# A change to a kernel

A Trainium2 kernel in raw Bass. Each change is traced through the code before it is run; then its result is given, and at the end why.

## The inputs

From the reference program:

~~~python
D_MODEL = 1024
BATCH = 1
SEQ = 256
DEPTH = 1
SSM_HEADS = 16
SSM_HEAD_DIM = 64
SSM_WIDTH = SSM_HEADS * SSM_HEAD_DIM
SSM_GROUPS = 2
SSM_STATE = 128
CONV_WIDTH = 4
CHUNK = 128
CONV_DIM = SSM_WIDTH + 2 * SSM_GROUPS * SSM_STATE
ATT_HEADS = 16
ATT_HEAD_DIM = 64
ATT_WIDTH = ATT_HEADS * ATT_HEAD_DIM
Q_BLOCK = 128
MIX_WIDTH = SSM_WIDTH + ATT_WIDTH
D_FF = 4 * D_MODEL
SPLITS = [SSM_WIDTH,
          SSM_WIDTH + CONV_DIM,
          SSM_WIDTH + CONV_DIM + SSM_HEADS,
          SSM_WIDTH + CONV_DIM + SSM_HEADS + ATT_WIDTH,
          SSM_WIDTH + CONV_DIM + SSM_HEADS + 2 * ATT_WIDTH,
          SSM_WIDTH + CONV_DIM + SSM_HEADS + 3 * ATT_WIDTH]
IN_COLS = SPLITS[-1] + ATT_HEADS
DEEPNORM_ALPHA = (2.0 * DEPTH) ** 0.25
DEEPNORM_BETA = (8.0 * DEPTH) ** -0.25
LN_EPS = 1e-5
RMS_EPS = 1e-5
DEPTH_2 = 2
N_MIXERS = 4
N_MEM = 256
EPS = 1e-6
NEG = -1e30
D_FF_2 = ((8 * D_MODEL // 3 + 255) // 256) * 256
POOL_WINDOWS = (2, 4, 8, 16)
NSA_HEADS = 16
def setup_inputs(seed=0):
    out = dict(first_inputs(seed))
    for name, value in second_inputs(seed + 1).items():
        if name != "x":
            out[name + "_2"] = value
    return out
def setup_inputs(seed=0):
    import zlib
    import numpy as np
    out = dict(_drawn_inputs(seed))
    spreads = {}
    factors = {'b_ada': 3.237,
     'conv_b': 8.0,
     'ssm_norm_w': 3.103,
     'attn_norm_w': 3.121,
     'ln1_b': 5.349,
     'ln2_b': 5.633,
     'ffn1_norm_2': 5.324,
     'mix_norm_2': 3.997,
     'xattn_norm_2': 8.0,
     'mem_norm_2': 8.0,
     'ffn2_norm_2': 6.377,
     'pool_b_2': 3.204,
     'nsa_cmp_pos_2': 2.68,
     'final_norm_2': 2.804}
    for name, (base, spread) in spreads.items():
        noise = np.random.default_rng([zlib.crc32(name.encode()), seed]).standard_normal(out[name].shape)
        drawn = base * np.exp(spread * noise) if base else spread * noise
        out[name] = __import__('jax').numpy.asarray(drawn.astype(out[name].dtype))
    for name, factor in factors.items():
        out[name] = (out[name] * factor).astype(out[name].dtype)
    return out
~~~

## The kernel

This version passes the check below. Parts that the changes do not touch are left out, as marked.

~~~python
from contextlib import ExitStack
import concourse.bass as bass
from concourse import mybir
F32 = mybir.dt.float32
F32R = mybir.dt.float32r
ACT = mybir.ActivationFunctionType
ALU = mybir.AluOpType
AX = mybir.AxisListType
P = 128
S = 256
D = 1024
KC = D // P
# ... lines 13 to 22 left out
RING = 4
SLOT = 2048
# ... lines 25 to 36 left out
_FFN = lambda l, f: [(f"f{f}in{l}", HID2, SLOT), (f"f{f}out{l}", 16, 11 * P)]
_XMEM = lambda l: [(f"xk{l}", 4, SLOT), (f"xv{l}", 4, SLOT)]
_PIECES = {"xk1a": ("xk1", 0), "xk1b": ("xk1", 1), "xk1c": ("xk1", 2)}
_XATTN = lambda l: [(f"xq{l}", 4, SLOT), (f"xo{l}", 4, SLOT)]
STAGES = (_XMEM(0) + [("dtf", 1, 256), ("xbc", 6, SLOT), ("z", 4, SLOT), ("q", 4, SLOT),
                      ("k", 4, SLOT), ("v", 4, SLOT), ("wouta", 4, SLOT), ("woutb", 4, SLOT),
                      ("xk1a", 1, SLOT), ("ffin", 16, SLOT), ("ffout", 16, SLOT), ("xk1b", 1, SLOT)]
          + _FFN(0, 1) + [("pool", 1, SLOT)] + _XATTN(0) + _FFN(0, 2)
          + _FFN(1, 1) + [("nq", 4, SLOT), ("nkc", 1, SLOT), ("nvs", 1, SLOT),
                          ("nvc", 1, SLOT), ("nvw", 1, SLOT), ("cmpk", 2, SLOT),
                          ("nks", 1, SLOT), ("ng", 1, 384), ("nkw", 1, SLOT),
                          ("cmpv", 2, SLOT), ("xk1c", 2, SLOT), ("xv1", 4, SLOT), ("no", 4, SLOT)] + _XATTN(1) + _FFN(1, 2))
MOD_SLOTS, MOD_FIRST, MOD_LATE = 24, 8, 20
_FAMILIES = {
    "att": ([("fox", 32), ("xa0", 8), ("nsw", 64), ("xa1", 8)],
            {k: None for k in ("qk", "l", "p", "tp", "pt", "pv")} | {"o": 4}),
    "res": ([("wout", 1), ("ln1", 1), ("ffout", 1), ("ln2", 1), ("f1out0", 1), ("pool", 1), ("xo0", 1),
             ("f2out0", 1), ("f1out1", 1), ("no", 1), ("xo1", 1), ("f2out1", 1)],
            {"hi": 8, "lo": 8, "sq": 8, "acc": 8, "mean": 1, "root": 1}),
    "norm": ([("wout", 1), ("ffout", 1)],
             {"xsum": 5, "shift": 1, "cent": 8, "sq8": 8, "qsum": 6, "s1": 1, "mu": 1, "s2": 1, "m": 2, "var": 1,
              "c2": 8, "dev": 1, "rt": 1, "rb": 1, "xn": 8, "ax": 1}),
    "ffn": ([("ffin", 16), ("f1in0", 22), ("f2in0", 22), ("f1in1", 22), ("f2in1", 22)],
            {k: None for k in ("sg", "h", "hi", "lo")}),
    "tok": ([("mem", 1), ("dtf", 1), ("ln2", 1), ("end", 1)], {"rt": 1, "rb": 1}),
    "start": ([("h0mod", 1), ("kT", 1), ("memN", 1)], {"done": 1}),
    "first": ([("mem0", 8), ("w0", 3)], {"hi": None, "lo": None}),
    "pool": ([("consts", 1), ("pad", 1), ("late", 1), ("band", 1)], {"set": 1}),
    "tokens": ([("xv0", 2), ("v", 2)], {"bank": None}),
    "mix": ([("ssmt", 1), ("foxt", 1), ("xa0t", 1), ("nsat", 1), ("xa1t", 1)],
            {"y": 1, "tr": 4, "hi": 8, "lo": 8}),
}
_ODD = {("wout", "hi"): 0, ("wout", "lo"): 0, ("wout", "sq"): 0,
        ("wout", "acc"): 0, ("wout", "mean"): 0, ("wout", "root"): 0,
        ("ffout", "acc"): 0, ("ffout", "mean"): 0, ("ffout", "root"): 0,
        ("ln1", "sq"): 0, ("ln1", "acc"): 0, ("ln1", "mean"): 0, ("ln1", "root"): 0,
        ("ffout", "hi"): 0, ("ffout", "lo"): 0, ("ffout", "sq"): 0, ("ffin", "sg"): 0,
        ("f2out1", "hi"): 0, ("f2out1", "lo"): 0,
        ("f1out1", "mean"): 2, ("f1out1", "root"): 2,
        ("nsw", "o"): 8, ("foxt", "y"): 2, ("xa0t", "y"): 0, ("nsat", "y"): 0, ("xa1t", "y"): 0}
SHARED = {}
for _fam, (_steps, _kinds) in _FAMILIES.items():
    for _kind, _each in _kinds.items():
        _before = 0
# ... lines 81 to 86 stand in the diff
        self.source, self.first = _PIECES.get(name, (name, 0))
def plan():
    out, n, j = {}, 0, 0
    for name, slots, size in STAGES:
        out[name] = Stage(name, slots, size, n, j)
        n += slots
        if name not in ("pool", "xk1a", "xk1b"):
            j += slots // 2 if name[:3] == "cmp" or name[0] == "f" and "out" in name else slots
    return out
def build(nc, w, xT_d, memT_d, par_d, rows_d, cond_d, out_d):
    st = plan()
    split_order = [(s, k) for s in st.values() for k in range(s.slots)]
    mem_kv = nc.dram_tensor("mem_kv", (2, P, KC * S), F32).ap()
    mem_k1 = nc.dram_tensor("mem_k1", (2, P, 2 * S), F32).ap()
    ctx = ExitStack()
    with ctx:
        def sb(name, shape, dt=F32, stack=ctx):
            return stack.enter_context(nc.sbuf_tensor(name, shape, dt))
        def sem(name):
            return ctx.enter_context(nc.semaphore(name))
        with ExitStack() as a:
            raw = [sb(f"raw{b}", [P, SLOT], F32, a) for b in range(RING)]
        w_lo = [sb(f"w_lo{b}", [P, SLOT], F32R) for b in range(RING)]
        w_hi = [sb(f"w_hi{b}", [P, SLOT], F32R) for b in range(RING)]
        X = sb("X", [P, KC, S])
        sb("ahead_of_x", [P, 240])
        x_hi = sb("x_hi", [P, KC, S], F32R)
        x_lo = sb("x_lo", [P, KC, S], F32R)
        sb("behind_x", [P, 152])
        memN = sb("memN", [P, KC, S])
        par = sb("par", [P, NPAR])
        rows = sb("rows", [P, 64])
        ident = sb("ident", [P, P])
        U = sb("U", [P, P])
        SG = sb("SG", [P, S])
        mask = sb("mask", [P, S])
        ones_d = sb("ones_d", [P, P])
        ones = sb("ones", [P, P])
        zero = sb("zero", [P, 1])
        early = sb("early", [P, 1])
        eps1 = sb("eps1", [P, 1])
        eps2 = sb("eps2", [P, 1])
        mod = sb("mod", [P, 48])
        mod1 = sb("mod1", [P, 48])
# ... lines 131 to 149 left out
        tok = {n: sb("tok_" + n, [P, 2, 32]) for n in ("v", "mag", "e", "den", "y", "y2", "poly", "sp")}
# ... lines 151 to 160 left out
        def place(name, shape, dt, kib):
            with ExitStack() as a:
                if kib:
                    sb(f"pad_{name}", [P, int(kib * 256)], F32, a)
                return sb(name, shape, dt, a)
# ... lines 166 to 189 left out
        mod_w = [place(f"mod_w{k}", [P, SLOT], F32, kib) for k, kib in enumerate((8, 40, 0, 32))]
        mod_w2 = [place(f"mod_x{k}", [P, SLOT], F32, kib) for k, kib in enumerate((8, 40))]
        mod_w3 = [place(f"mod_y{k}", [P, SLOT], F32, kib) for k, kib in enumerate((24, 56))]
        mh = place("mh", [P, KC, S], F32R, 48)
        ml = place("ml", [P, KC, S], F32R, 56)
        V0 = place("V0", [P, 2, D], F32, 16)
        xc = place("xc", [P, 2, D], F32, 48)
        Y = place("Y", [P, 2, D], F32, 56)
        BT = place("BT", [P, 2, P], F32, 72)
        xce = place("xce", [P, D], F32, 68)
        CB = place("CB", [P, 4, P], F32, 78)
        qT = place("qT", [P, KC, S], F32, 16)
        qz = [place(f"qz{b}", [P, KC, S], F32, (16, 64)[b]) for b in range(2)]
        kT = place("kT", [P, KC, S], F32, 24)
        V = place("V", [P, 2, D], F32, 48)
        ks = place("ks", [P, 2, G_KV, S], F32, 24)
        kw = place("kw", [P, 2, G_KV, S], F32, 32)
        kz = [place(f"kz{b}", [P, KC, S], F32, (24, 56)[b]) for b in range(2)]
        vs = place("vs", [P, 2, 256], F32, 48)
        vw = place("vw", [P, 2, 256], F32, 50)
        Z = place("Z", [P, G_KV, S], F32, 52)
        bk = place("bk", [P, CMP_J, G_KV, NCMP], F32, 56)
        bk_hi = [place(f"bk_hi{b}", [P, CMP_J, 60], F32R, 60 + 8 * b) for b in range(2)]
        bk_lo = [place(f"bk_lo{b}", [P, CMP_J, 60], F32R, 64 + 8 * b) for b in range(2)]
        Xk = place("Xk", [P, KC, S], F32, 40)
        Xv = place("Xv", [P, 2, D], F32, 8)
        LC = place("LC", [P, 2, H * NCMP], F32, 52)
        HX = place("HX", [P, 2, HB], F32, 54)
        VB = place("VB", [P, 512], F32, 56)
        GH = [place(f"GH{b}", [GB, 256], F32, 58 + b) for b in range(2)]
        UT = place("UT", [P, 2, D], F32, 22)
        m1h = [place(f"m1h{k}", [P, KC, S], F32R, 72) for k in range(2)]
        m1l[0] = place("m1l0", [P, KC, S], F32R, 16)
        m1f[0] = place("m1f0", [P, KC, S], F32, 16)
        k1 = [place(f"k1{k}", [P, 2, S], F32, (48, 60)[k]) for k in range(2)]
        band = place("band", [P, 4, 3 * P], F32, 54)
        arena = sb("arena", [P, 80 * 256])
        def pb(name):
            return ctx.enter_context(nc.psum_tensor(name, [P, 512], F32))
        G = [pb(f"G{b}") for b in range(2)]
        L = [pb(f"L{b}") for b in range(2)]
        T = [pb(f"T{b}") for b in range(2)]
        O = [pb(f"O{b}") for b in range(2)]
        pool_bank = T + O
        turn_bank = T + L
        mix_bank = G + [L[1], L[0]]
        sems = {}
        def q(name):
            key = SHARED[name][0] if name in SHARED else name.replace(".", "_")
# ... lines 239 to 244 stand in the diff
        s_hi = sem("s_hi")
        s_lo = sem("s_lo")
        s_mm = sem("s_mm")
        s_ev = [sem(f"s_ev{b}") for b in range(2)]
        s_in = sem("s_in")
        s_par = sem("s_par")
        s_rows = sem("s_rows")
        s_spill = sem("s_spill")
        s_back = sem("s_back")
        s_out = sem("s_out")
        def mod_buffer(k):
            if k < MOD_FIRST:
                return mod_w[k % 4], (k % 4, 16 * (k // 4 + 1))
            if k >= MOD_LATE:
                k -= MOD_LATE
                return mod_w3[k % 2], (6 + k % 2, 16 * (k // 2 + 1))
            k -= MOD_FIRST
            return mod_w2[k % 2], (4 + k % 2, 16 * (k // 2 + 1))
        beside_slots = {"fox": [("wouta", 0), ("wouta", 1), ("wouta", 2)],
                        "nsw": [("xv1", 0), ("xv1", 1), ("xv1", 2)]}
        beside_steps = {"fox": 2 * H, "nsw": 4 * H}
        beside_ahead = {"fox": AHEAD, "nsw": 1}
        beside_done = {"fox": 0, "nsw": 7}
        def turn_starts(attention_name):
            count = len(beside_slots[attention_name])
            return [beside_steps[attention_name] * k // count for k in range(count + 1)]
        def turn_of(attention_name, step):
            starts = turn_starts(attention_name)
            for turn in range(len(starts) - 1):
                if starts[turn] <= step < starts[turn + 1]:
                    return turn, step - starts[turn], starts[turn + 1] - starts[turn]
            return None, 0, 0
        def quarters(attention_name, step, first):
            turn, part, steps = turn_of(attention_name, step)
            return turn, [k for k in range(4) if turn is not None and part == steps * (first + k) // 8]
        def mem_out(name, slot):
            return Xk[:, 2 * slot + 4:2 * slot + 6, :] if name == "xk1c" else Xv[:, :, slot * 256:(slot + 1) * 256]
        def xbc_slot(slot):
            return (slot + 4) % 6
        def pc(name, k=0):
            return par[:, COL[name] + k:COL[name] + k + 1]
        def bc(ap, shape):
            return ap.broadcast_to(shape)
        class Chain:
            def __init__(self, eng, name):
                self.eng, self.sem, self.n = eng, q(name), 0
            def __call__(self, ins):
                self.n += 1
                ins.then_inc(self.sem, 1)
                self.eng.wait_ge(self.sem, self.n)
        def taken(eng, j, i=0, groups=4):
            eng.wait_ge(s_ev[j % 2], j // 2 + 1 + i * (groups // 2))
        def all_taken(eng, j):
            for back in (1, 2):
                taken(eng, j - back)
        def tiles2(bank):
            return bank[:, :].rearrange("p (f c) -> p f c", f=2)
        def h8(ap):
            return ap.rearrange("p (h d) -> p h d", h=8)
        block = ctx.enter_context(nc.Block())
        @block.sync
        def _(sp):
            sp.dma_start(par[:], par_d).then_inc(s_par, 16)
            for half in range(2):
                tiles = slice(half * KC // 2, (half + 1) * KC // 2)
                sp.dma_start(memN[:, tiles, :], memT_d[:, tiles, :]).then_inc(q(f"mem_in{half}"), 16)
            sp.dma_start(raw[0][:, 0:SLOT // 2], w["xk0"][0][:, 0:SLOT // 2]).then_inc(q("w0.in"), 16)
            sp.dma_start(raw[0][:, SLOT // 2:SLOT], w["xk0"][0][:, SLOT // 2:SLOT]).then_inc(s_load[0], 16)
            def load(s, slot, i=0):
# ... lines 314 to 319 stand in the diff
                if s.name == "xo0":
                    sp.wait_ge(s_mm, st["f1out0"].n0 + 16)
                    sp.wait_ge(s_spill, 32)
                    sp.dma_start(Xk[:], mem_kv[0]).then_inc(s_back, 16)
                    sp.dma_start(Xv[:], mem_kv[1]).then_inc(s_back, 16)
                if turns >= 2:
                    with sp.Fori(0, turns) as i:
                        for slot in range(RING):
                            load(s, slot, i)
                for slot in range(turns * RING if turns >= 2 else 0, s.slots):
                    if s.n0 + slot:
                        load(s, slot)
                    if s.n0 + slot == 1:
                        sp.dma_start(rows[:], rows_d).then_inc(s_rows, 16)
                        sp.dma_start(cond[:], cond_d).then_inc(s_rows, 16)
                    if s.n0 + slot == 5:
                        sp.dma_start(X[:], xT_d).then_inc(s_in, 16)
                    if s.name == "xbc" and slot == 4:
                        sp.wait_ge(q("kT.done"), nth("kT.done", 1))
                        sp.dma_start(mem_kv[0], kT[:]).then_inc(s_spill, 16)
                        all_taken(sp, st["dtf"].j0)
                        sp.dma_start(mem_kv[1], V0[:]).then_inc(s_spill, 16)
            for ft in range(KC):
                sp.wait_ge(q("final"), ft + 1)
                sp.dma_start(out_d[:, ft, :], T8[:, ft, :]).then_inc(s_out, 16)
            sp.wait_ge(s_out, 16 * KC)
        @block.tensor
        def _(pe):
            mm = nc.tensor.matmul
            def mm3(out, l_hi, l_lo, r_hi, r_lo, start, stop):
                mm(out, l_hi, r_hi, start=start, stop=False)
                mm(out, l_hi, r_lo, start=False, stop=False)
                return mm(out, l_lo, r_hi, start=False, stop=stop)
            def slot_begins(s, slot, j, i, groups):
                pe.wait_ge(s_lo, s.n0 + slot + 1 + i * RING)
                if j is not None and j >= 2:
                    pe.wait_ge(s_ev[j % 2], j // 2 + i * (groups // 2))
            def gemm_a(s, slot, j, x_h, x_l, kn=KC, nf=2, k0=0, start=True, stop=True,
                       ready=None, i=0, groups=4, between=None, at=(1, 0), in_halves=None):
                n = s.n0 + slot
                slot_begins(s, slot, j if start else None, i, groups)
                wh = w_hi[n % RING][:, 0:kn * nf * P].rearrange("p (k f c) -> p k f c", k=kn, f=nf)
                wl = w_lo[n % RING][:, 0:kn * nf * P].rearrange("p (k f c) -> p k f c", k=kn, f=nf)
                by_input = [(f, k) for k in range(kn) for f in range(nf)]
                by_output = [(f, k) for f in range(nf) for k in range(kn)]
# ... lines 365 to 393 left out
            def gemm_tokens(s, name, x_h, x_l):
                for slot in range(4):
                    half, part = divmod(slot, 2)
# ... lines 397 to 428 left out
            def share(attention_name, at_, x_h, x_l, ready=None):
# ... lines 430 to 442 left out
                for both in range(done + part * (2 * KC - done) // steps, done + (part + 1) * (2 * KC - done) // steps):
                    f, k = divmod(both, KC)
# ... lines 445 to 464 left out
            def by_token(bank, src, start, stop):
                for t in range(2):
                    last = mm(bank[:, t:t + 1], src[:, t * P:(t + 1) * P], ones_d[:, 0:1], start=start and t == 0, stop=stop and t == 1)
                return last
            def filling(name, turn):
# ... lines 470 to 473 left out
                def triples(count):
# ... lines 475 to 479 left out
                    for both in range(done[0], done[0] + count):
                        f, k = divmod(both, KC)
# ... lines 482 to 516 left out
            def transposes(name, src, half_ready):
                for b in range(4):
                    if b % 2 == 0:
                        half_ready(b // 2)
                    for f in range(2):
                        for t in range(2):
                            ft = 2 * b + f
                            last = nc.tensor.transpose(turn_bank[b][:, f * S + t * P:f * S + t * P + P],
                                                       src[:, t, ft * P:(ft + 1) * P], ident[:])
# ... lines 526 to 586 left out
            gemm_tokens(st["xv0"], "xv0", mh, ml)
# ... lines 588 to 597 left out
            for cg in range(4):
                c, g = divmod(cg, 2)
# ... lines 600 to 605 left out
            drop = tok["sp"][:, :, H:2 * H]
# ... lines 607 to 610 left out
            for b in range(4):
                t, fh = divmod(b, 2)
# ... lines 613 to 701 left out
            def ffn_in(s, ready, after_first=None, pair=False, inside=None):
# ... lines 703 to 709 left out
                turns = s.slots // RING - 1
# ... lines 711 to 713 left out
                for slot in range(4 + 4 * turns, s.slots):
# ... lines 715 to 811 left out
            for keys_, values in (("nkc", "nvs"), ("nvc", "nvw")):
                gemm_a(st[keys_], 0, st[keys_].j0, x_hi, x_lo)
                gemm_b(st[values], 0, st[values].j0, x_hi, x_lo)
# ... lines 815 to 868 left out
            for t in range(2):
                pe.wait_ge(q("nc.w"), t + 1)
                for half in range(2):
                    last = nc.tensor.transpose(T[t][0:HB, half * P:(half + 1) * P],
                                               LC[:, t, half * HB:(half + 1) * HB], ident[:])
                last.then_inc(q("nc.tp"), 1)
            first_values(range(3, 7))
            for t in (1, 0):
                pe.wait_ge(q("nc.pt"), t + 1)
                for half in range(2):
                    mm((O, L)[t][half][:, :], PT[t][0:HB, half, :], VB[0:HB, :], start=True, stop=True)\
                        .then_inc(q("nc.pv"), 1)
            def qk_nsa(both, t, bank):
                branch, h = divmod(both, H)
                nk = P * (t + 1)
                return mm(bank[:, 0:nk], qT[:, h // 2, t * P:(t + 1) * P], (ks, kw)[branch][:, h % 2, h // 4, 0:nk],
                          start=True, stop=True)
            def pv_nsa(both, c):
                branch, h = divmod(both, H)
                return (vs, vw)[branch][:, c, (h // 4) * HD:(h // 4 + 1) * HD]
            pe.wait_ge(q("nc.o"), 2)
            pe.wait_ge(q("nc.oo"), 2)
            pe.wait_ge(q("nsa.halves"), 4)
            pe.wait_ge(q("nsa.zero"), 2)
            attention("nsw", 2 * H, HD, lambda t: P * (t + 1), qk_nsa, pv_nsa,
                      lambda step: share("nsw", step, x_hi, x_lo))
            gemm_b(st["xv1"], 3, st["xv1"].j0 + 3, x_hi, x_lo)
            transposes("nsat", AO, lambda half: pe.wait_ge(q("nsa.sum"), 6 + 2 * half))
            for slot in range(4):
                gemm_a(st["no"], slot, st["no"].j0 + slot, hid_hi, hid_lo,
                       ready="nsat.lo" if slot == 0 else None)
            xattn(1, "no")
            ffn(1, 2, "xo1")
            pe.wait_ge(q("f2out1.acc"), nth("f2out1.acc", KC - 1))
            by_token(T[0], acc, True, False)
            pe.wait_ge(q("f2out1.sq"), nth("f2out1.sq", KC))
            by_token(T[0], T8[:, KC - 1, :], False, True).then_inc(q("f2out1.mean"), 1)
            pe.wait_ge(q("end.rt"), nth("end.rt", 1))
            for t in range(2):
                last = mm(O[0][:, t * P:(t + 1) * P], bc(RT[:, t:t + 1], [P, P]), ident[:], start=True, stop=True)
            last.then_inc(q("end.rb"), 1)
        @block.scalar
        def _(act):
            act_ = nc.scalar.activation
            own = Chain(act, "act_own")
# ... lines 914 to 920 stand in the diff
                    split(*split_order[at[0]])
                    at[0] += 1
            def result(s, slot, i=0):
                act.wait_ge(s_mm, s.n0 + slot + 1 + i * RING)
            def slim_copy(name, width):
                s = st[name]
                result(s, 0)
                act_(accq[0:width, :], G[s.j0 % 2][0:width, 0:S], ACT.Copy).then_inc(q(f"{name}.rt"), 1)
            def root(name, bank, eps, event=".mean", count=1, out=Rs[:]):
                act.wait_ge(q(name + event), nth(name + event, count))
                act_(out, bank, ACT.Sqrt, bias=eps[:]).then_inc(q(name + ".root"), 1)
            def copies(s, outs, func=ACT.Copy, scale=1.0):
                for slot in range(s.slots):
                    splits_to(s.n0 + slot + AHEAD)
                    result(s, slot)
                    act_(outs(slot), tiles2(G[(s.j0 + slot) % 2]), func, scale=scale).then_inc(s_ev[(s.j0 + slot) % 2], 1)
            def token_bank(s, name, slot, t, dst, scale=1.0):
                half = slot // 2
                j = s.j0 + 2 * half + t
                if t == 0:
                    act.wait_ge(q(name + ".bank"), nth(name + ".bank", half + 1))
                else:
                    result(s, slot)
                act_(dst[:, t, half * 512:(half + 1) * 512], G[j % 2][:, :], ACT.Copy, scale=scale).then_inc(s_ev[j % 2], 1)
            def row_squares(name, src, junk):
                act.wait_ge(q(name + ".in"), nth(name + ".in", 1))
                for t in range(2):
                    act_(junk, src[:, t, :], ACT.Square, accum_out=rtok[:, t:t + 1]).then_inc(q(name + ".ss"), 1)
                    act.wait_ge(q(name + ".ss"), nth(name + ".ss", t + 1))
                act_(rtoks[:], rtok[:], ACT.Sqrt, bias=eps1[:], scale=1.0 / D).then_inc(q(name + ".root"), 1)
            def features_hi(name, chunk0, gain=None):
                for b in range(4):
                    act.wait_ge(q(name + ".tr"), nth(name + ".tr", b + 1))
                    for f in range(2):
                        ft = 2 * b + f
                        act_(hid_hi[:, chunk0 + ft, :], turn_bank[b][:, f * S:(f + 1) * S], ACT.Copy,
                             scale=pc(gain, ft) if gain else 1.0).then_inc(q(name + ".hi"), 1)
            def beside(attention_name, u, out):
                turn, parts = quarters(attention_name, u, 0)
                for part in parts:
                    name, slot = beside_slots[attention_name][turn]
                    t, k = split_order[st[name].n0 + slot + beside_ahead[attention_name]]
                    n, each = t.n0 + k, t.size // 4
                    c = slice(part * each, (part + 1) * each)
                    if part == 0:
                        act.wait_ge(s_load[n % RING], 16 * (n // RING + 1))
                    last = act_(w_hi[n % RING][:, c], raw[n % RING][:, c], ACT.Copy)
                    if part == 3:
                        last.then_inc(s_hi, 1)
                        at[0] += 1
                ends = [min(start + 1, beside_steps[attention_name]) for start in turn_starts(attention_name)[1:]]
                if out and u in ends:
                    take_mem(*beside_slots[attention_name][ends.index(u)])
            def take_mem(name, slot):
                j = st[name].j0 + slot
                result(st[name], slot)
                act_(mem_out(name, slot), tiles2(G[j % 2]), ACT.Copy).then_inc(s_ev[j % 2], 1)
            def attention(name, heads, keys, base, beside_=lambda u: None):
                for u in range(2 * heads):
                    h, t = divmod(u, 2)
                    act.wait_ge(q(name + ".l"), nth(name + ".l", u + 1))
                    if u >= 2:
                        act.wait_ge(q(name + ".tp"), nth(name + ".tp", u - 1))
                    nk, col = keys(t), base + t * heads + h
                    act_(Pr[u % 2][:, 0:nk], Lm[u % 2][:, 0:nk], ACT.Exp, bias=nmax[:, col:col + 1], scale=-1.0,
                         accum_out=ssum[:, col:col + 1]).then_inc(q(name + ".p"), 1)
                    beside_(u)
                beside_(2 * heads)
            def hi_and_squares(name, ft, gain, squares=True):
                if gain:
                    act_(x_hi[:, ft, :], X[:, ft, :], ACT.Copy, scale=pc(*gain(ft))).then_inc(q(name + ".hi"), 1)
                if squares:
                    act_(T8[:, ft, :], X[:, ft, :], ACT.Square).then_inc(q(name + ".sq"), 1)
            def residual(name, s, gain, nf, per, after=None):
                for g in range(KC // nf):
                    if s.name != "pool":
                        splits_to(s.n0 + g * per + per - 1 + AHEAD)
                        taken(act, s.j0 + g)
                    else:
                        act.wait_ge(q("pmix.u"), g + 1)
                    for f in range(nf):
                        hi_and_squares(name, g * nf + f, gain)
                    if after:
                        after(g)
            def ffn_in(s, before, width, chunks):
                def slot_(slot, i=0):
                    j = s.j0 + slot
                    if chunks == 2:
                        result(s, slot, i)
                        act_(sg[slot % 2][:, :], G[j % 2][:, :], ACT.Relu).then_inc(s_ev[j % 2], 1)
                    else:
                        taken(act, j, i)
                        act_(sg[slot % 2][:, 0:S], gu[slot % 2][:, 0, :], ACT.Silu).then_inc(q(s.name + ".sg"), 1)
                    act.wait_ge(q(s.name + ".h"), nth(s.name + ".h", slot + 1 + i * RING))
# ... lines 1015 to 1024 left out
                turns = (s.slots - AHEAD) // RING - 1
# ... lines 1026 to 1030 left out
                for slot in range(4 + 4 * turns, s.slots):
# ... lines 1032 to 1037 left out
            for part in range(4):
                c = slice(part * SLOT // 4, (part + 1) * SLOT // 4)
                act.wait_ge(*((q("w0.in"), 16) if part < 2 else (s_load[0], 16)))
                act_(w_hi[0][:, c], raw[0][:, c], ACT.Copy).then_inc(q("w0.hi") if part < 3 else s_hi, 1)
# ... lines 1042 to 1051 left out
            s = st["xv0"]
            act.wait_ge(q("mem.rt"), nth("mem.rt", 1))
            for slot in range(4):
                splits_to(s.n0 + slot + AHEAD)
                if slot % 2:
                    for t in range(2):
                        token_bank(s, "xv0", slot, t, V0, RT[:, t:t + 1])
# ... lines 1059 to 1088 left out
            for slot in range(s.slots):
# ... lines 1090 to 1108 left out
            for b in range(4):
                t, fh = divmod(b, 2)
# ... lines 1111 to 1287 left out
            def both_halves(s, turn, dst, shift):
# ... lines 1289 to 1291 left out
                for half in range(2):
                    for to in range(2):
                        d_ = shift * to
                        a_, b_ = slice(half * 64, half * 64 + 64), slice(to * 64, to * 64 + 64)
                        last = act_(dst(to)[b_, half:G_KV:2, 0:S - d_], gu[turn % 2][a_, :, d_:S], ACT.Copy)
                last.then_inc(q("nsa.halves"), 1)
            def values(name, out):
                s = st[name]
                splits_to(s.n0 + AHEAD)
                result(s, 0)
                if name == "nvs":
                    act.wait_ge(q("nsa.rt"), 1)
                for t in range(2):
                    last = act_(out[:, t, :], G[s.j0 % 2][:, t * 256:(t + 1) * 256], ACT.Copy, scale=RT[:, t:t + 1])
                last.then_inc(s_ev[s.j0 % 2], 1)
            for b, name in enumerate(("nkc", "nvc")):
                splits_to(st[name].n0 + AHEAD + b)
                both_halves(st[name], b, lambda to: Z, 1)
                splits_to(st[name].n0 + 1 + AHEAD + b)
                if b == 1:
                    values("nvw", vw)
# ... lines 1313 to 1316 left out
                if b == 0:
                    values("nvs", vs)
# ... lines 1319 to 1325 left out
            both_halves(st["nks"], 2, lambda to: ks[:, to], 0)
# ... lines 1327 to 1355 left out
            both_halves(st["nkw"], 3, lambda to: kw[:, to], 0)
# ... lines 1357 to 1376 left out
        def _(dve):
# ... lines 1378 to 1409 left out
            def split(s, slot, i=0):
                b = (s.n0 + slot) % RING
                dve.wait_ge(s_hi, s.n0 + slot + 1 + i * RING)
                v.tensor_tensor(w_lo[b][:, 0:s.size], raw[b][:, 0:s.size], w_hi[b][:, 0:s.size].bitcast(F32),
# ... lines 1414 to 1420 left out
            def splits_over(s):
                for slot in range(s.slots):
# ... lines 1423 to 1426 left out
            def row_scale(name, src):
                dve.wait_ge(q(name + ".root"), nth(name + ".root", 1))
                own(v.reciprocal(rtok[:], rtoks[:]))
                for t in range(2):
                    last = v.tensor_scalar(src[:, t, :], src[:, t, :], rtok[:, t:t + 1], None, ALU.mult)
# ... lines 1432 to 1440 left out
            def beside(attention_name, step):
                turn, parts = quarters(attention_name, step, 4)
                for part in parts:
# ... lines 1444 to 1449 left out
                    last = v.tensor_tensor(w_lo[n % RING][:, c], raw[n % RING][:, c], w_hi[n % RING][:, c].bitcast(F32),
# ... lines 1451 to 1503 left out
            def residual(name, s, nf, per, factor, gain):
# ... lines 1505 to 1508 left out
                for g in range(KC // nf):
                    j = s.j0 + g
                    if s.name == "pool":
# ... lines 1512 to 1515 left out
                        src = tiles2(mix_bank[g])
                    else:
                        splits_to(s.n0 + g * per + per - 1 + AHEAD)
                        result(s, g * per + per - 1)
                        src = G[j % 2][:, 0:nf * S].rearrange("p (f c) -> p f c", f=nf)
                    for f in range(nf):
                        ft = g * nf + f
                        last = v.scalar_tensor_tensor(X[:, ft, :], src[:, f, :],
# ... lines 1524 to 1532 left out
            def ffn_in(s, before, width, chunks, lead=RING, beside_=None):
# ... lines 1534 to 1566 left out
                turns = (s.slots - AHEAD - lead) // RING
# ... lines 1568 to 1571 left out
                for slot in range(lead + RING * turns, s.slots):
                    slot_(slot, lambda: splits_to(s.n0 + slot + AHEAD))
                lo(s.slots - 1)
# ... lines 1575 to 1579 left out
            for part in range(4):
                c = slice(part * SLOT // 4, (part + 1) * SLOT // 4)
                dve.wait_ge(*((q("w0.hi"), nth("w0.hi", part + 1)) if part < 3 else (s_hi, 1)))
                v.tensor_tensor(w_lo[0][:, c], raw[0][:, c], w_hi[0][:, c].bitcast(F32), ALU.subtract)\
# ... lines 1584 to 1617 left out
            all_taken(dve, st["xv0"].j0)
            v.tensor_tensor(kT[:], kT[:], bc(R[:].unsqueeze(1), [P, KC, S]), ALU.mult).then_inc(q("kT.done"), 1)
            splits_over(st["xv0"])
# ... lines 1621 to 1639 left out
            def steps_and_gates():
# ... lines 1641 to 1644 left out
                own(v.scalar_tensor_tensor(tok["sp"][:], tok["v"][:], 0.0, tok["poly"][:], ALU.max, ALU.add))
                own(v.tensor_copy(dt_t[:], tok["sp"][:, :, 0:16]))
# ... lines 1647 to 1649 left out
            for slot in range(s.slots):
# ... lines 1651 to 1667 left out
            for b in range(4):
                t, fh = divmod(b, 2)
# ... lines 1670 to 1675 left out
            for u in range(9):
# ... lines 1677 to 1693 left out
                if u and u % 2 == 0:
                    c, g = divmod(u // 2 - 1, 2)
# ... lines 1696 to 1741 left out
            def layer_norm(name, s, gate0, nf, per, tiles, lo, fill):
                def next_split(slot, part):
                    n = fill.n0 + AHEAD + slot
                    c = slice(part * SLOT // 4, (part + 1) * SLOT // 4)
                    if part == 0:
                        dve.wait_ge(s_hi, n + 1)
                    last = v.tensor_tensor(w_lo[n % RING][:, c], raw[n % RING][:, c], w_hi[n % RING][:, c].bitcast(F32),
# ... lines 1749 to 1910 left out
            def gate_factors(half, t):
                branch, part = divmod(half, 2)
# ... lines 1913 to 1965 left out
        def _(pool):
# ... lines 1967 to 2005 left out
            for k in range(MOD_FIRST):
                pool.wait_ge(s_load[min(k, 2) + 1], 16)
# ... lines 2008 to 2044 left out
            def sums(name, src, event, tiles=KC):
                for ft in range(tiles):
                    event(ft)
                    if ft == 0:
                        ins = g_.tensor_copy(acc[:], src[:, 0, :])
                    else:
                        pool.wait_ge(q(name + ".acc"), nth(name + ".acc", ft))
                        ins = g_.tensor_tensor(acc[:], acc[:], src[:, ft, :], ALU.add)
# ... lines 2053 to 2055 left out
            def moments(name, s, nf, tiles):
                def added(event, count, dst, src, first):
                    if first:
                        g_.tensor_copy(dst[:], src).then_inc(q(event), 1)
                    else:
                        pool.wait_ge(q(event), nth(event, count))
                        g_.tensor_tensor(dst[:], dst[:], src, ALU.add).then_inc(q(event), 1)
# ... lines 2063 to 2081 left out
            memory_lo(1)
            moments("ffout", st["ffout"], 1, 6)
            squares("ln2")
            memory_keys_out(1, st["xk1b"])
            own(g_.memset(band[:], 1.0))
            for g in range(4):
                last_in = (2 << g) - 1
                for part, width in ((band[:, g, 0:S], S), (band[:, g, S:S + P], P)):
                    select(part, [[1, width]], -1, ALU.is_ge, 0.0)
                    select(part, [[-1, width]], 1, ALU.is_ge, 0.0, base=last_in)
                own(g_.tensor_tensor(band[:, g, 0:16], band[:, g, 0:16], icnt[:, g, :], ALU.mult))
                own(g_.tensor_scalar(band[:, g, 16:S + P], band[:, g, 16:S + P], 1.0 / (2 << g), None, ALU.mult))
                own(g_.tensor_tensor(band[:, g, 0:P], band[:, g, 0:P], ident[:], ALU.subtract))
                own(g_.tensor_tensor(band[:, g, S:S + P], band[:, g, S:S + P], ident[:], ALU.subtract))
            g_.nop().then_inc(q("band.set"), 1)
            squares("f1out0")
            squares("pool")
            squares("xo0")
            squares("f2out0")
            squares("f1out1")
            pool.wait_ge(s_mm, st["f1out1"].n0 + 16)
            pool.wait_ge(q("k1_out"), 32)
            for turn in range(2):
                g_.dma_start(Xk[:, 2 * turn:2 * turn + 2, :], mem_k1[turn]).then_inc(q("k1_back"), 16)
            zeros("nsa", ks[:, 0], ks[:, 1])
            zeros("nsa", kw[:, 0], kw[:, 1])
            pool.wait_ge(q("nc.o"), 2)
            pool.wait_ge(q("nc.oo"), 2)
            for k in range(8):
                half, t = divmod(k, 2)
                half %= 2
                pool.wait_ge(q("nsw.o"), nth("nsw.o", k + 1))
                view = AO[:, t, half * 512:(half + 1) * 512]
                if k >= 4:
                    pool.wait_ge(q("nsa.sum"), k - 3)
                g_.tensor_tensor(view, view, Ot[t][:], ALU.add).then_inc(q("nsa.sum"), 1)
            squares("no")
            squares("xo1")
            squares("f2out1", KC - 1)
def _cols(a):
    import numpy as np
    return np.ascontiguousarray(np.reshape(a, (-1, P)).T)
def _slots(a, cols):
    import numpy as np
# ... lines 2126 to 2136 stand in the diff
    return np.ascontiguousarray(np.transpose(a, (0, 2, 1, 3)).reshape(-1, P, 2 * D))
def _tiles(a, parts):
    import numpy as np
    k, n = a.shape
    a = np.reshape(a, (parts, k // P // parts, P, n // P, P))
    return np.ascontiguousarray(np.transpose(a, (3, 0, 2, 1, 4)).reshape(n // P * parts, P, -1))
def _pairs(a):
    import numpy as np
    k, n = a.shape
    a = np.reshape(a, (k // P, P, 2, n // 2 // P, P))
    return np.ascontiguousarray(np.transpose(a, (3, 1, 0, 2, 4)).reshape(n // 2 // P, P, -1))
def _features(a):
    import numpy as np
    return np.ascontiguousarray(np.transpose(np.reshape(a, (S, KC, P)), (2, 1, 0)))
def lay_out(x):
    import numpy as np
    g = lambda n: np.asarray(x[n])
    out = {}
    ada, w_in = g("w_ada")[0], g("w_in")[0]
    out["ada"] = _rows(ada)
    out["z"], out["xbc"] = _slots(w_in[:, :1024], 256), _slots(w_in[:, 1024:2560], 256)[[4, 5, 0, 1, 2, 3]]
# ... lines 2158 to 2164 stand in the diff
        for f in (1, 2):
# ... lines 2166 to 2172 stand in the diff
    nsa = g("nsa_w_in_2")[0]
    out["nq"] = _slots(nsa[:, :1024], 256)
    for k, name in enumerate(("nkc", "nvc", "nks", "nvs", "nkw", "nvw")):
        out[name] = _slots(nsa[:, 1024 + 256 * k:1280 + 256 * k], 256)
    out["ng"] = _slots(nsa[:, 2560:], 48)
    for k, name in enumerate(("cmpk", "cmpv")):
        w1 = g("nsa_cmp_w1_2")[0, k]
        out[name] = np.concatenate([_slots(w1[:D], 256), _slots(w1[D:], 256)])
    out["no"] = _slots(g("nsa_w_o_2")[0], 256)
    conv = g("conv_w")[0]
    w2 = np.reshape(g("nsa_cmp_w2_2")[0], (2, 2, P, HD))
    w2k = np.transpose(w2[0], (1, 0, 2))
    pos = np.reshape(g("nsa_cmp_pos_2")[0], (2, CMP_J, P))
    parts = {"b_ada": _cols(g("b_ada")),
             "conv_w": np.concatenate([_cols(conv[k]) for k in range(4)], 1), "conv_b": _cols(g("conv_b")),
             "ssm_w": _cols(g("ssm_norm_w")), "attn_w": _cols(g("attn_norm_w")),
             "ln1_g": _cols(g("ln1_g")), "ln1_b": _cols(g("ln1_b")), "ln2_g": _cols(g("ln2_g")),
             "ln2_b": _cols(g("ln2_b")), "ffn1": _cols(g("ffn1_norm_2")), "mix": _cols(g("mix_norm_2")),
             "xattn": _cols(g("xattn_norm_2")), "mem": _cols(g("mem_norm_2")), "ffn2": _cols(g("ffn2_norm_2")),
             "pool_b": _cols(g("pool_b_2")), "pool_s": _cols(g("pool_scale_2")), "final": _cols(g("final_norm_2")),
             "pos_k": pos[0].T, "pos_v": pos[1].T,
             "w2k": np.concatenate([w2k, w2k], 2).reshape(P, 256),
             "w2v": np.transpose(w2[1], (1, 0, 2)).reshape(P, 128)}
    par = np.ascontiguousarray(np.concatenate([parts[n] for n, _ in _WIDTHS], 1))
    rows = np.concatenate([g("dt_bias")[0], g("f_bias")[0], g("a_log")[0], g("d_skip")[0]])
    rows = np.ascontiguousarray(np.broadcast_to(rows, (P, 64)))
    cond = np.ascontiguousarray(np.broadcast_to(g("c"), (P, D)))
    return out, _features(g("x")[0]), _features(g("mem_2")[0]), par, rows, cond
def kernel(**inputs):
    import numpy as np
    import concourse.bacc as bacc
    from concourse.bass_utils import run_bass_kernel_spmd
    streams, x, mem, par, rows, cond = lay_out(inputs)
    nc = bacc.Bacc("TRN2", target_bir_lowering=False, num_devices=1)
    arrays = {}
    def given(name, a):
        arrays[name] = a
        return nc.dram_tensor(name, a.shape, F32, kind="ExternalInput").ap()
    w = {name: given("w_" + name, streams[name]) for name in streams}
    args = [given(n, a) for n, a in (("xT", x), ("memT", mem), ("par_in", par), ("rows_in", rows),
                                 ("cond_in", cond))]
    out = nc.dram_tensor("out", (P, KC, S), F32, kind="ExternalOutput").ap()
    build(nc, w, *args, out)
    got = run_bass_kernel_spmd(nc, [arrays], core_ids=[0]).results[0]["out"]
    return np.ascontiguousarray(np.transpose(got, (2, 1, 0)).reshape(1, S, D))
~~~

## The check

Each version is built for the chip and then run in the instruction-level simulator with its race detector on. The run must end, and the outputs must be finite and agree with the reference within bounds. A version can fail by a data race, a semaphore race, a deadlock, NaN or inf, wrong values, a read of memory that it has not written, or a refusal by the build. The simulator fills memory that was never written with NaN and refuses most reads of bytes that still belong to an earlier tile.

## Change 1, to the kernel above

~~~diff
--- before.py
+++ after.py
@@ -81,6 +81,7 @@
         for _step, _units in _steps:
             SHARED[f"{_step}.{_kind}"] = (f"{_fam}_{_kind}", _before)
             _before += _ODD.get((_step, _kind), _units if _each is None else _each)
+WIDE = ("xv0", "v")
 class Stage:
     def __init__(self, name, slots, size, n0, j0):
         self.name, self.slots, self.size, self.n0, self.j0 = name, slots, size, n0, j0
@@ -239,6 +240,13 @@
             if key not in sems:
                 sems[key] = sem(key)
             return sems[key]
+        def loads_to(n):
+            pieces = 0
+            for s in st.values():
+                for slot in range(s.slots):
+                    if s.n0 + slot <= n and (s.n0 + slot - n) % RING == 0:
+                        pieces += 2 if s.name in WIDE else 1
+            return 16 * pieces
         def nth(name, count):
             return (SHARED[name][1] if name in SHARED else 0) + count
         s_load = [sem(f"s_load{b}") for b in range(RING)]
@@ -314,6 +322,13 @@
                 n = s.n0 + slot
                 if n >= RING:
                     sp.wait_ge(s_mm, n - RING + 1 + i * RING)
+                if s.name in WIDE:
+                    half, part = divmod(slot, 2)
+                    for h in range(2):
+                        to = raw[n % RING][:, :].rearrange("p (k h c) -> p k h c", h=2, k=KC // 2)[:, :, h, :]
+                        src = w[s.source][2 * half + h][:, part * (SLOT // 2):(part + 1) * (SLOT // 2)]
+                        sp.dma_start(to, src.rearrange("p (k c) -> p k c", k=KC // 2)).then_inc(s_load[n % RING], 16)
+                    return
                 sp.dma_start(raw[n % RING][:, 0:s.size], w[s.source][s.first + slot + i * RING]).then_inc(s_load[n % RING], 16)
             for s in st.values():
                 turns = s.slots // RING
@@ -914,7 +929,7 @@
             at = [0]
             def split(s, slot, i=0):
                 n = s.n0 + slot
-                act.wait_ge(s_load[n % RING], 16 * (n // RING + 1) + 16 * i)
+                act.wait_ge(s_load[n % RING], loads_to(n) + 16 * i)
                 act_(w_hi[n % RING][:, 0:s.size], raw[n % RING][:, 0:s.size], ACT.Copy).then_inc(s_hi, 1)
             def splits_to(k):
                 while at[0] <= min(k, len(split_order) - 1):
@@ -2126,11 +2141,6 @@
     k, n = a.shape
     a = np.reshape(a, (k // P, P, n // cols, cols))
     return np.ascontiguousarray(np.transpose(a, (2, 1, 0, 3)).reshape(n // cols, P, -1))
-def _wide(a):
-    import numpy as np
-    k, n = a.shape
-    a = np.reshape(a, (2, k // (2 * P), P, n // 512, 512))
-    return np.ascontiguousarray(np.transpose(a, (3, 0, 2, 1, 4)).reshape(n // 256, P, -1))
 def _rows(a):
     import numpy as np
     a = np.reshape(a.T, (a.shape[1] // (2 * P), 2, P, D))
@@ -2158,7 +2168,6 @@
     out["dtf"] = _slots(np.concatenate([w_in[:, 2560:2576], w_in[:, 5648:5664]], 1), 32)
     for k, name in enumerate("qkv"):
         out[name] = _slots(w_in[:, 2576 + 1024 * k:3600 + 1024 * k], 256)
-    out["v"] = _wide(w_in[:, 4624:5648])
     out["wouta"], out["woutb"] = _slots(g("w_out")[0][:D], 256), _slots(g("w_out")[0][D:], 256)
     out["ffin"], out["ffout"] = _slots(g("w_ff_in")[0], 256), _tiles(g("w_ff_out")[0], 2)
     for l in range(2):
@@ -2166,7 +2175,7 @@
             out[f"f{f}in{l}"] = _pairs(g(f"ffn{f}_w_in_2")[l])
             out[f"f{f}out{l}"] = _tiles(g(f"ffn{f}_w_out_2")[l], 2)
         kv = g("xattn_w_kv_2")[l]
-        out[f"xk{l}"], out[f"xv{l}"] = _slots(kv[:, :1024], 256), (_slots(kv[:, 1024:], 256), _wide(kv[:, 1024:]))[l == 0]
+        out[f"xk{l}"], out[f"xv{l}"] = _slots(kv[:, :1024], 256), _slots(kv[:, 1024:], 256)
         out[f"xq{l}"], out[f"xo{l}"] = _slots(g("xattn_w_q_2")[l], 256), _slots(g("xattn_w_o_2")[l], 256)
     pool = np.reshape(g("pool_w_2")[0], (4, 2, P, 256))
     out["pool"] = np.ascontiguousarray(np.transpose(pool, (2, 0, 1, 3)).reshape(1, P, -1))
~~~

### Trace

1. The diff, hunk by hunk.
 - `WIDE = ("xv0", "v")` is a new module constant.
 - `loads_to(n)` inside `build` counts increments of `s_load[n % RING]` up to load n, with two pieces for each WIDE slot.
 - `load` on the sync queue: a WIDE slot becomes two DMAs into `raw[n % RING]`, each adding 16 to `s_load[n % RING]`.
 - Scalar-engine `split`: its wait changes from `16 * (n // RING + 1)` to `loads_to(n)`, still with `+ 16 * i`.
 - `_wide` is removed, `out["v"]` keeps its `_slots` form, and `xv0` is laid out by `_slots`.

2. Slot numbers, from `STAGES` and `plan`.
 - xk0 0-3, xv0 4-7, dtf 8, xbc 9-14, z 15-18, q 19-22, k 23-26, v 27-30, wouta 31-34, woutb 35-38.
 - xv0 covers residues 0, 1, 2, 3 and v covers 3, 0, 1, 2. Each ring semaphore therefore gains one extra 16 at xv0 and one more at v. From n = 31 on, each stands 32 above the old count.

3. Do the two pieces rebuild the wide layout?
 - Old `_wide`: slot 2·half+part holds [p, k of 4, 512] for column block `half` and contraction half `part`.
 - New `to`: `"p (k h c) -> p k h c"` with k=4, h=2 gives c=256, so piece h fills columns 256h to 256h+255 of each 512.
 - New source: `w[s.source][2 * half + h]` is a `_slots` block [P, 8·256]; the slice `part * 1024` takes k tiles 4·part to 4·part+3.
 - For slot 3, half=1 and part=1: blocks 2 and 3 supply columns 512-1023, with k tiles 4-7. The old index (1, 1) named the same elements.
 - Both sides are [128, 4, 256]. The partition is dim 0, as the Trainium skill's DMA page requires of an SBUF-side pattern, and runs are 1 KiB. The two pieces write disjoint columns. The layout is right.

4. Slot reuse and the early return.
 - `sp.wait_ge(s_mm, n - RING + 1 + i * RING)` stands above the new branch, so both pieces follow the release of the slot.
 - `turns` is 1 for both stages, so the `Fori` branch is not taken and `i` is 0.
 - `return` leaves only `load`; the X load after `s.n0 + slot == 5` stays in the caller. Nothing is lost.

5. `loads_to` by hand.
 - n=0: 16. The first half of w0 increments `w0.in` and the second half `s_load[0]`, so 16 agrees.
 - n=4: loads 0 and 4, 1+2 pieces, 48.
 - n=8: 64.
 - n=27: loads 3, 7, 11, 15, 19, 23, 27 with two doubled, 9 pieces, 144.
 - A looped stage adds 16 per turn, and no WIDE slot falls in a loop. `split` waits for exact totals.

6. Can sharing one semaphore between two pieces in flight let `split` pass early?
 - The Trainium skill's DMA page warns that an intermediate value of a shared semaphore does not tell which bytes landed.
 - `split` waits for the sum of both pieces, and the next load of that ring slot waits on `s_mm` until this slot has been multiplied, which needs its split. The full count can come only from both pieces. This wait holds.

7. Which other printed waits read `s_load`?
 - `pool.wait_ge(s_load[min(k, 2) + 1], 16)` concerns loads 1-3, before any WIDE slot; 16 is still right.
 - The w0 wait at 16 is likewise unchanged.
 - Scalar `beside` has `act.wait_ge(s_load[n % RING], 16 * (n // RING + 1))`, and the diff leaves it alone.

8. `beside` for fox.
 - It takes `split_order[st["wouta"].n0 + slot + beside_ahead[...]]`, so n = 31 + slot + `AHEAD` for slots 0, 1, 2. The value of `AHEAD` is in a left-out line, but as a lead over wouta it is not negative, so n is at least 31, after v.
 - With n = 33 for example: residue 1, wait value 16·9 = 144.
 - Contributions to `s_load[1]`: load 1 16, load 5 32, loads 9, 13, 17, 21, 25 16 each, load 29 32. The total before load 33 is 160, and after it 176.
 - 144 is below 160. The wait is met without load 33 landing; indeed the split of slot 29 already waited for `loads_to(29)` = 160 on this same queue.
 - n = 31, 32, 34 and later give the same shortfall of 32: the old total is two increments of 16 below what the target load now completes.

9. Does something else order that read after the DMA?
 - The next line is `act_(w_hi[n % RING][:, c], raw[n % RING][:, c], ACT.Copy)`, reading the buffer the sync queue's DMA writes.
 - The DMA's sole increment is on `s_load[n % RING]`, and nothing printed waits for its new full total before this copy.
 - The tensor engine learns of slot n only through `s_lo`, which follows `s_hi`, which follows this copy; that chain runs the wrong way.
 - `act.wait_ge(q(name + ".l"), ...)` in `attention` ties the step to the logits, which do not consume slot n.
 - Being issued early on the sync queue gives no completion order; the Trainium skill names the completion semaphore as the ordering the author has. The read of `raw` is unordered with the DMA write.

10. nsw has the same fault.
 - `beside` takes xv1 slots 0-2 plus 1, after v, and waits with the same old formula, 32 short. It comes later in the program than fox.

11. Is this instead a semaphore race or a hang?
 - Every stale threshold is too low, so no wait blocks for ever.
 - In the fox case 144 lies below a value already observed on this queue, so the wait is not left to competing increments; it simply protects nothing.
 - The consequence is memory: scalar reads of `raw[n % RING]` beside a DMA write. Stale weights could also give wrong values, but only if the load is actually late.

12. Weighing.
 - The data rearrangement and `split` hold. The scalar `beside` waits keep the old count, two increments below what the doubled stages now produce, from the first fox turn on. The missing order exists on every schedule, so the race detector is expected to report a data race on a `raw` buffer first, whether or not the values come out right.

Verdict before the run: it fails with a data race (chance of passing: 4 in 100).

### Result

The version failed with a data race.

~~~text
RaceCondition: Single-core race (core 0)
READ(raw1) without proper synchronization with prior op WRITE(raw1) that updates s_load1 to 176, but this READ only waited on s_load1 >= 160. The prior op is SDMA packets on HWDGE queue of SP (qSPDynamicHW) engines 0,1,2,3,4,5,6,7,8,9,10,11,12,13,14,15 (#50 on engine 0).
Prior Instruction I-135 :  SP DMACopy wait:S[s_mm]>=30 out=[dt.float32@raw1_set:[[2048, 128], [1, 2048]]] in=[dt.float32@w_wouta_set+524288:[[2048, 128], [1, 2048]]] queue=qSPDynamicHW mode=Copy oob_is_err=True cce_op=AluOpType.bypass single_packet=False ant_dge_precooked=True  update:S[s_load1]+=16
Current Instruction I-10657 : ACT Activation wait:S[s_load1]>=144 out=[dt.float32r@w_hi1_set:[[2048, 128], [1, 512]]] in=[dt.float32@raw1_set:[[2048, 128], [1, 512]], 0, 1, 0] func=ActivationFunctionType.Copy 
~~~

## Trying a fix

Step 8 found it: scalar `beside` waits for 144 on `s_load1`, already reached at 160, while wouta slot 2 (load 33, `s_mm` >= 30) completes at 176. Its wait needs `loads_to(n)`; the same line serves the nsw case of step 10.

~~~diff
--- before.py
+++ after.py
@@ -979,5 +979,5 @@
                     c = slice(part * each, (part + 1) * each)
                     if part == 0:
-                        act.wait_ge(s_load[n % RING], 16 * (n // RING + 1))
+                        act.wait_ge(s_load[n % RING], loads_to(n))
                     last = act_(w_hi[n % RING][:, c], raw[n % RING][:, c], ACT.Copy)
                     if part == 3:
~~~

For load 33 `loads_to` gives 176, which needs that load's own completion, so the copy from `raw[1]` is ordered after the write. The nsw turns get their totals from the same call. No wait exceeds what the issued loads supply, since `loads_to(n)` counts only the loads of that ring slot up to load n. The remaining risk is an old count in a left-out line, or a fault in the new layout that the race hid; both seem small. Chance of passing: 90 in 100.

The patched version passed the check.

The run confirms that the one changed wait removes the reported race and that no further fault stops the check; the patched version was not run on a chip. The patch cures the fault: the scalar copy now waits for its own load's full count. It adds no order beyond that and keeps the whole change. The forecast's remark on left-out lines was a caution, not a basis for the patch.

## Why change 1 failed

The deciding rule is that a wait protects a read only if its threshold cannot be reached without the increments of the DMA being read. It follows from the code's arithmetic; the Trainium skill's DMA page adds that only the full completion count shows that the data has landed. Before the change each load added 16, so the old formula was the exact total. A chip is exposed too: if the DMA is late, the copy can read some or all of the previous load's weights (not run).

The trace in hindsight. Step 8 decided it: it found the stale formula in `beside`, put the shortfall at 32, and its example load is the reported one. It left `AHEAD` open, since that line is left out, and rested only on its not being negative. Step 9 rested on the printed lines giving no other order, and the message confirms that for this read. Step 10's nsw turns go through the same line, so the patched version raises their wait as well; no run reported them separately. The passing run also raised nothing against the layout and the `split` waits that steps 3 and 6 cleared.

To carry over. When a load is split into several DMAs that each increment a ring semaphore, recompute every later wait on that semaphore, including a second reader with its own copy of the count formula, as `beside` had beside `split`.
